# A change to a kernel

A Trainium2 kernel in raw Bass. Each change is traced through the code before it is run; then its result is given, and at the end why.

## The inputs

From the reference program:

~~~python
D_MODEL = 1024
BATCH = 1
SEQ = 512
DEPTH = 2
HALF = D_MODEL // 2
HGRN_HEADS = 4
HGRN_DIM = HALF // HGRN_HEADS
HGRN_CHUNK = 64
FOX_HEADS = 8
FOX_DIM = HALF // FOX_HEADS
LRU_WIDTH = HALF
LRU_BLOCKS = 8
LRU_BLOCK_DIM = LRU_WIDTH // LRU_BLOCKS
LRU_C = 8.0
CONV_WIDTH = 4
SB_HEADS = 8
SB_DIM = HALF // SB_HEADS
Q_BLOCK = 128
D_FF = -(-8 * D_MODEL // (3 * 256)) * 256
N_EVEN = (DEPTH + 1) // 2
N_ODD = DEPTH // 2
ALPHA = (2 * DEPTH) ** 0.25
BETA = (8 * DEPTH) ** -0.25
EVEN_IN = 7 * HALF + FOX_HEADS
ODD_IN = 2 * LRU_WIDTH + 3 * HALF
EPS = 1e-5
MLA_HEADS = 4
MLA_Q_LORA = 384
MLA_KV_LORA = 256
MLA_NOPE_DIM = 128
MLA_ROPE_DIM = 64
MLA_V_DIM = 128
MLA_WIDTH = MLA_HEADS * MLA_V_DIM
ROPE_THETA = 10000.0
MLSTM_HEADS = 4
MLSTM_HEAD_DIM = 64
MLSTM_WIDTH = MLSTM_HEADS * MLSTM_HEAD_DIM
MLSTM_CONV = 5
MLSTM_CHUNK = 64
FNET_GROUPS = 4
FNET_GROUP_DIM = 64
FNET_WIDTH = FNET_GROUPS * FNET_GROUP_DIM
MIX_WIDTH = MLA_WIDTH + MLSTM_WIDTH + FNET_WIDTH
def setup_inputs(seed=0):
    out = dict(first_inputs(seed))
    for name, value in second_inputs(seed + 1).items():
        if name != "x":
            out[name + "_2"] = value
    return out
def setup_inputs(seed=0):
    import zlib
    import numpy as np
    out = dict(_drawn_inputs(seed))
    spreads = {}
    factors = {'ev_fox_bf': 200.0,
     'hgrn_lb': 5.236,
     'ev_hgrn_norm_g': 8.0,
     'od_conv_b': 2.778,
     'od_gate_a_b': 8.0,
     'od_gate_x_b': 8.0,
     'ffn1_norm_2': 4.626,
     'mix_norm_2': 2.941,
     'mla_q_norm_2': 8.0,
     'mla_kv_norm_2': 8.0,
     'mlstm_conv_b_2': 3.094,
     'mlstm_i_bias_2': 8.0,
     'mlstm_head_norm_2': 22.623,
     'mlstm_skip_2': 8.0,
     'fnet_b_2': 14.085,
     'ffn2_norm_2': 6.132,
     'ple_gate_norm_2': 27.598,
     'ple_post_norm_2': 19.202,
     'final_norm_2': 21.867}
    for name, (base, spread) in spreads.items():
        noise = np.random.default_rng([zlib.crc32(name.encode()), seed]).standard_normal(out[name].shape)
        drawn = base * np.exp(spread * noise) if base else spread * noise
        out[name] = __import__('jax').numpy.asarray(drawn.astype(out[name].dtype))
    for name, factor in factors.items():
        out[name] = (out[name] * factor).astype(out[name].dtype)
    return out
~~~

## The kernel

This version passes the check below. Parts that the changes do not touch are left out, as marked.

~~~python
from collections import namedtuple
from contextlib import ExitStack, contextmanager
import numpy as np
import concourse.bass as bass
from concourse import mybir
F32 = mybir.dt.float32
F32R = mybir.dt.float32r
BF16 = mybir.dt.bfloat16
I32 = mybir.dt.int32
ACT = mybir.ActivationFunctionType
ALU = mybir.AluOpType
AX = mybir.AxisListType
P = 128
T = 512
NB = T // P
D = 1024
DT = D // P
HALF_T = 4
# ... lines 19 to 24 left out
HEADS = 8
HD = 64
MLA_HEADS = 4
# ... lines 28 to 64 left out
class WeightStream:
# ... lines 66 to 77 left out
    def fetch(self, sp, S, jobs, start=0):
# ... lines 79 to 94 left out
    def high(self, act, S, off, k, u, size):
# ... lines 96 to 99 left out
        self.nc.scalar.copy(self.hi[:, j % 2, 0:size], self.raw[:, s, 0:size]).then_inc(S.high_ready, 1)
# ... lines 101 to 106 left out
    def first(self, part, eng, S, ready):
# ... lines 108 to 111 left out
    def next(self, part, eng, S, off, k, u, lead=1):
# ... lines 113 to 130 left out
class Input:
# ... lines 132 to 159 left out
    def on_act(self, nc, C, act, S, ring):
# ... lines 161 to 163 left out
        for t in range(self.ready, self.tiles):
# ... lines 165 to 172 left out
            else:
                nc.scalar.copy(hi[:, t, :], self.scaled_tile(ring, t)).then_inc(S.x_high, 1)
# ... lines 175 to 209 left out
class Statistics:
    SEMS = " squared sq_added h_added row_sums stat_step var_ready centred taken stats_done table_in"
    def __init__(self, C, kind, eps, x=None, rstd=None, ahead=False):
# ... lines 213 to 233 left out
    def end_pe(self, nc, C, pe, S, h_done, h_done0, squares, sq_sum, h_sum):
# ... lines 235 to 247 left out
        if layer:
            for t in range(CENTRED, DT):
                nc.tensor.matmul(centred(C, t), C.ident, C.h[:, t, :], start=True, stop=False)
# ... lines 251 to 269 left out
    def end_act(self, nc, C, act, S, jobs=0):
# ... lines 271 to 286 left out
        mm = nc.tensor.matmul(bank[:, :], C.ident_bf, C.con_bf[:, :, :], start=True, stop=True)
# ... lines 288 to 327 left out
    def end_act(self, nc, C, act, S, jobs=0):
# ... lines 329 to 332 left out
def rstd_chain(nc, C, act, S, bank):
    act.wait_ge(S.row_sums, 1)
    nc.scalar.activation(C.rstd[:, :], bank[:, :], ACT.Ln, bias=C.eps[EPS_2]).then_inc(S.logged, 1)
    act.wait_ge(S.logged, 1)
# ... lines 337 to 339 left out
def linear_stage(nc, C, segments, source=None, stats=None, finish=None, side=None):
# ... lines 341 to 355 left out
def linear_block(nc, C, segments, jobs, source, stats, finish, side, ring, squares, sq_sum, h_sum):
    W = C.W
    xhi, xlo = source.into if source and source.into else (C.xhi, C.xlo)
    with stage(nc, LINEAR + (side.SEMS if side else "")) as S, nc.Block() as block:
# ... lines 360 to 368 left out
        def _(pe):
# ... lines 370 to 379 left out
            for g in segments:
# ... lines 381 to 403 left out
                else:
                    if seen_tok:
                        pe.wait_ge(S.evacuated_tok, NB * seen_tok)
                    for i in range(g.jobs):
                        pe.wait_ge(S.low_ready, g.off + i + 1)
                        for b in range(NB):
                            for q in range(g.kt):
# ... lines 411 to 415 left out
                                first, last = kt == 0, kt == g.jobs * g.kt - 1
                                mm = three(nc, out, xs, w, first, last)
# ... lines 418 to 431 left out
        def consume(eng, who, part):
            W.first(part, eng, S, S.high_ready if who == "act" else S.low_ready)
# ... lines 434 to 513 left out
def to_tiles(nc, dst, first=0, tiles=1, scale=1.0, func=ACT.Copy):
    def write(act, S, k, u, t, psum):
        at = first + tiles * u + t + tiles * 4 * k
        return nc.scalar.activation(dst[:, bass.ds(at, 1), :], psum[:, :], func, scale=scale)
    return write
def to_token_rows(nc, dst):
    def write(dve, S, b, psum):
        return nc.vector.tensor_copy(dst[:, b, :], psum)
# ... lines 522 to 544 left out
def ffn_stage(nc, C, keep, scale, source, stats):
# ... lines 546 to 548 left out
    with ExitStack() as ctx:
# ... lines 550 to 553 left out
        with stage(nc, "multiplied high_ready low_ready gate_ready hid_ready hid_high hid_low "
# ... lines 555 to 591 left out
            def _(act):
# ... lines 593 to 597 left out
                def up(k, u):
# ... lines 599 to 605 left out
                    else:
                        act.wait_ge(S.hid_ready, u // 2 + 3 + 2 * k)
                        nc.scalar.copy(hhi[:, bass.ds(u // 2 + 2 * k, 1), :],
# ... lines 609 to 640 left out
            def _(dve):
                dve.sem_inc(S.hid_ready, 2)
                W.first(W.low, dve, S, S.low_ready)
# ... lines 644 to 680 left out
def rms_ffn_stage(nc, C, scale, gain=None, summed=None, after=None, p_dram=None):
# ... lines 682 to 685 left out
    with ExitStack() as ctx:
        hhi = ctx.enter_context(sbuf(nc, "hidden_high", [P, FT, T], F32R))
        hlo = ctx.enter_context(sbuf(nc, "hidden_low", [P, FT, T], F32R))
        with stage(nc, "multiplied high_ready low_ready x_high x_low row_sums table_in logged rstd_in "
# ... lines 690 to 731 left out
            def _(act):
# ... lines 733 to 742 left out
                def up(k, u):
# ... lines 744 to 750 left out
                    else:
                        act.wait_ge(S.hid_ready, u // 2 + 3 + 2 * k)
                        nc.scalar.copy(hhi[:, bass.ds(u // 2 + 2 * k, 1), :],
# ... lines 754 to 817 left out
def second_in_stage(nc, C, L, prj, mv, mix, lat_hi, lat_lo, M, qs, kn, v):
# ... lines 819 to 835 left out
    if True:
        rq = (C.sq_sum[:, :], C.sq_last[:, :])
        with stage(nc, "multiplied high_ready low_ready evacuated evacuated_tok tiled row_sums table_in logged "
# ... lines 839 to 916 left out
            def _(act):
# ... lines 918 to 920 left out
                for j in range(jobs):
                    if j < jobs - 1:
                        W.job(W.high, act, S, j + 2)
                    if j == 0:
                        act.wait_ge(S.row_sums, 2)
                        nc.scalar.activation(C.rstd[:, :], C.bank[6][:, :], ACT.Ln,
                                             bias=C.eps[EPS_2]).then_inc(S.logged, 1)
                        nc.scalar.activation(x_col, C.bank[7][:, 0:NB], ACT.Ln,
                                             bias=C.eps[EPS_2]).then_inc(S.logged, 1)
                        act.wait_ge(S.logged, 2)
# ... lines 931 to 948 left out
                    if j == gates_job + 1:
                        act.wait_ge(S.evacuated, 4 + gates_job + 1)
                        nc.scalar.copy(kr[0:HD, :], prj[0:HD, 11, :]).then_inc(S.k_copied, 1)
                        nc.scalar.copy(kr[HD:P, :], prj[0:HD, 11, :]).then_inc(S.k_copied, 1)
# ... lines 953 to 988 left out
            def _(dve):
# ... lines 990 to 1012 left out
                def convolve(t):
# ... lines 1014 to 1017 left out
                    src, dst = prj[:, 5 + t, :], M.xc[:, t, :]
                    def tap(j):
                        return C.par("m_conv_w", 10 * L + 2 * j + t)
                    chain(nc.vector.tensor_scalar(dst, src, tap(2), C.par("m_conv_b", 2 * L + t), ALU.mult, ALU.add))
                    for n, j in enumerate((0, 1, 3, 4)):
                        s = j - 2
                        o, i = (slice(-s, T), slice(0, T + s)) if s < 0 else (slice(0, T - s), slice(s, T))
                        ins = nc.vector.scalar_tensor_tensor(dst[:, o], src[:, i], tap(j), dst[:, o], ALU.mult,
# ... lines 1026 to 1043 left out
                def sum_halves(g):
                    dve.wait_ge(S.evacuated, 4 + 11 + g)
                    first, second = mix[:, 1 + g, 0:T // 2], mix[:, 1 + g, T // 2:]
                    nc.vector.tensor_tensor(prj[:, 9 + g, 0:T // 2], first, second, ALU.add).then_inc(S.halved, 1)
                    nc.vector.tensor_tensor(prj[:, 9 + g, T // 2:], first, second, ALU.subtract).then_inc(S.halved, 1)
# ... lines 1049 to 1062 left out
                for j in range(jobs):
# ... lines 1064 to 1109 left out
                    if j in n_of:
                        n, tiles = n_of[j], 4 if j == kn_job else 3
                        dst, r = ([kn[:, t, :] for t in range(4)], rq[1]) if j == kn_job else (
                            q_tile[3 * (j - uq):], rq[0])
                        dve.wait_ge(S.lat_rstd, 2)
                        for t in range(tiles):
# ... lines 1116 to 1120 left out
                            nc.vector.tensor_tensor(dst[t], C.bank[(n + t) % 4][:, :], r,
# ... lines 1122 to 1164 left out
                mm = nc.tensor.matmul(C.bank[6][:, :], C.ones_mean, sq[:, t, :], start=t == 0,
                                      stop=t == DT - 1)
            mm.then_inc(S.summed, 1)
def final_norm_stage(nc, C, out):
    with sbuf(nc, "result", [P, DT, T], F32) as res, stage(nc, "scaled stored") as S, \
            nc.Block() as block:
        @block.vector
        def _(dve):
            for t in range(DT):
                nc.vector.scalar_tensor_tensor(res[:, t, :], C.h[:, t, :], C.par("final_norm", t),
                                               C.rstd[:, :], ALU.mult, ALU.mult).then_inc(S.scaled, 1)
        @block.sync
        def _(sp):
            for t in range(0, DT, 2):
                sp.wait_ge(S.scaled, t + 2)
                sp.dma_start(out[:, t:t + 2, :], res[:, t:t + 2, :]).then_inc(S.stored, 16)
# ... lines 1181 to 1187 stand in the diff
    with ExitStack() as ctx:
        def sb(name, shape):
# ... lines 1190 to 1196 stand in the diff
        inv = sb("inv_total", [P, n_units])
        with stage(nc, "scored top_ready bias_ready exp_done turned turned_used summed_v inv_ready "
                       "normed o_turned o_used" + (side.SEMS if side else "")) as S, nc.Block() as block:
            @block.tensor
            def _(pe):
                for n in range(n_units + 3):
                    if side:
                        side.on_pe(nc, C, pe, S, n)
                    if n < n_units:
                        if n >= 2:
                            pe.wait_ge(S.exp_done, n - 1)
                        scores(pe, C.bank[n % 2], units[n][1], units[n][0],
                               keys(n)).then_inc(S.scored, 1)
                    m = n - 1
                    if 0 <= m < n_units:
                        pe.wait_ge(S.exp_done, m + 1)
                        if m >= 2:
                            pe.wait_ge(S.turned_used, m - 1)
                        for b in range(keys(m) // P):
                            mm = nc.tensor.transpose(C.bank[2 + m % 2][:, b * P:(b + 1) * P],
                                                     probs[:, m % 2, b * P:(b + 1) * P], C.ident)
                        mm.then_inc(S.turned, 1)
                    m = n - 2
                    if 0 <= m < n_units:
                        pe.wait_ge(S.turned_used, m + 1)
                        if m >= 2:
                            pe.wait_ge(S.normed, m - 1)
                        h = units[m][1]
                        nk = keys(m) // P
                        tile = h * width // P * P
                        for b in range(nk):
                            mm = nc.tensor.matmul(C.bank[4 + m % 2][:, 0:P],
                                                  probs_t[:, m % 2, b * P:(b + 1) * P],
                                                  v[:, b, tile:tile + P],
# ... lines 1231 to 1245 stand in the diff
            def _(act):
                for n in range(n_units + 4):
                    if n < n_units:
                        act.wait_ge(S.bias_ready, n + 1)
                        if n >= 2:
                            act.wait_ge(S.turned, n - 1)
                        nc.scalar.activation(probs[:, n % 2, 0:keys(n)], C.bank[n % 2][:, 0:keys(n)],
                                             ACT.Exp, bias=bias[:, n:n + 1], scale=scale,
                                             accum_out=total[:, n:n + 1]).then_inc(S.exp_done, 1)
# ... lines 1255 to 1266 stand in the diff
                    if n < n_units:
                        dve.wait_ge(S.scored, n + 1)
                        nc.vector.tensor_reduce(top[:, n:n + 1], C.bank[n % 2][:, 0:keys(n)], AX.X,
                                                ALU.max).then_inc(S.top_ready, 1)
                        dve.wait_ge(S.top_ready, n + 1)
                        nc.vector.tensor_scalar(bias[:, n:n + 1], top[:, n:n + 1], -scale, None,
                                                ALU.mult).then_inc(S.bias_ready, 1)
                    m = n - 1
                    if 0 <= m < n_units:
                        dve.wait_ge(S.turned, m + 1)
                        if m >= 2:
                            dve.wait_ge(S.summed_v, m - 1)
                        nc.vector.tensor_copy(probs_t[:, m % 2, 0:keys(m)],
# ... lines 1280 to 1286 stand in the diff
                        dve.wait_ge(S.summed_v, m + 1)
# ... lines 1288 to 1294 stand in the diff
                        side.on_dve(nc, C, dve, S, n)
def hgrn_stage(nc, C, prj, kk, va, masks):
    with ExitStack() as ctx:
        def sb(name, shape):
            return ctx.enter_context(sbuf(nc, name, shape, F32))
        NL = LEVELS + 1
        N = HALF_T * NL
        more = sb("level_inputs", [P, NL - 4, T])
        X = [C.ring[:, i, :] if i < 4 else more[:, i - 4, :] for i in range(NL)]
        masked = sb("masked", [P, 3, T])
        eb, qd = C.sq_sum, C.sq_last
        kht = sb("k_to_end_t", [P, NB - 1, P])
        state = sb("state", [P, NB - 1, P])
        norm = C.rstd
        level_mask = [C.ident] + [masks[:, l, :] for l in range(LEVELS)]
        q = [prj[:, h, :] for h in range(HALF_T)]
        b = [prj[:, 4 + h, :] for h in range(HALF_T)]
        g = [prj[:, 8 + h, :] for h in range(HALF_T)]
        k = [kk[:, h, :] for h in range(HALF_T)]
# ... lines 1314 to 1317 left out
        with stage(nc, "table_in diff_ready decay_ready eb_ready k_ready q_ready qd_ready level_done masked_ready "
                       "level_used turned copied state_done state_ready o_done squared var logged rstd_ready "
                       "y_ready") as S, nc.Block() as block:
            @block.scalar
            def _(act):
# ... lines 1323 to 1328 left out
                def rstd(h):
                    act.wait_ge(S.var, h + 1)
                    nc.scalar.activation(norm[:, :], C.bank[4][:, :], ACT.Ln, scale=1.0 / P,
                                         bias=C.eps[EPS]).then_inc(S.logged, 1)
                    act.wait_ge(S.logged, h + 1)
# ... lines 1334 to 1336 left out
                for m in range(N):
# ... lines 1338 to 1341 left out
                    else:
                        first, second = halves(X[i], i)
                        nc.scalar.activation(first, first, ACT.Exp, scale=-1.0).then_inc(S.decay_ready, 1)
                        nc.scalar.activation(second, second, ACT.Exp).then_inc(S.decay_ready, 1)
                    if i == 3:
# ... lines 1347 to 1349 left out
                        nc.scalar.copy(kht[:, :, :], C.bank[4][:, 0:(NB - 1) * P].rearrange(
# ... lines 1351 to 1361 left out
            def _(dve):
# ... lines 1363 to 1441 left out
                normed(HALF_T - 2)
            @block.tensor
            def _(pe):
# ... lines 1445 to 1463 left out
                def variance(h):
                    pe.wait_ge(S.squared, h + 1)
                    pe.wait_ge(S.copied, min(h + 2, HALF_T))
                    nc.tensor.matmul(C.bank[4][:, :], C.ones, norm[:, :], start=True,
                                     stop=True).then_inc(S.var, 1)
                for n in range(N):
# ... lines 1470 to 1482 left out
                    if l == 0:
# ... lines 1484 to 1486 left out
                        if h >= 2:
                            pe.wait_ge(S.logged, h - 1)
                        for c in range(NB - 1):
                            mm = nc.tensor.transpose(C.bank[4][:, c * P:(c + 1) * P], X[0][:, c * P:(c + 1) * P],
                                                     C.ident)
# ... lines 1492 to 1497 left out
                            mm = nc.tensor.matmul(C.bank[5][:, c * P:(c + 1) * P], kht[:, c, :],
                                                  va[:, c, h * P:(h + 1) * P], start=True, stop=True)
                        mm.then_inc(S.state_done, 1)
                    if n >= 2:
                        add_level(n - 2)
                    if h and l == 6:
                        variance(h - 1)
                add_level(N - 2)
                add_level(N - 1)
                keep_warm(nc, C, C.bank[0], 10)
class HgrnEnd:
    SEMS = " squared var logged rstd_ready y_step high low"
    SPLIT = (9, 12, 15, 18)
    def __init__(self, prj):
        self.prj, self.q, self.g = prj, prj[:, HALF_T - 1, :], prj[:, 8 + HALF_T - 1, :]
    def on_act(self, nc, C, act, S, n):
        norm = C.rstd[:, :]
        if n == 1:
            nc.scalar.activation(norm, C.bank[7][:, :], ACT.Square).then_inc(S.squared, 1)
        if n == 4:
            act.wait_ge(S.var, 1)
            nc.scalar.activation(norm, C.bank[6][:, :], ACT.Ln, scale=1.0 / P, bias=C.eps[EPS]).then_inc(S.logged, 1)
            act.wait_ge(S.logged, 1)
            nc.scalar.activation(norm, norm, ACT.Exp, scale=-0.5).then_inc(S.rstd_ready, 1)
        if n in self.SPLIT:
            t = self.SPLIT.index(n)
            act.wait_ge(S.y_step, 2)
            nc.scalar.copy(C.xhi[:, t, :], self.prj[:, t, :]).then_inc(S.high, 1)
    def on_pe(self, nc, C, pe, S, n):
# ... lines 1527 to 1535 stand in the diff
            nc.vector.scalar_tensor_tensor(self.q, C.bank[7][:, :], C.par("hgrn_norm"), C.rstd[:, :], ALU.mult,
                                           ALU.mult).then_inc(S.y_step, 1)
            dve.wait_ge(S.y_step, 1)
            nc.vector.tensor_tensor(self.q, self.q, self.g, ALU.mult).then_inc(S.y_step, 1)
        if n - 1 in self.SPLIT:
            t = self.SPLIT.index(n - 1)
            dve.wait_ge(S.high, t + 1)
            nc.vector.tensor_tensor(C.xlo[:, t, :], self.prj[:, t, :], C.xhi[:, t, :].bitcast(F32),
                                    ALU.subtract).then_inc(S.low, 1)
class DecaySide:
    SEMS = (" masks_in eps_set zeroed warmed set dve_step lb_in lb_exp negated plus f_ready logs_ready scanned biased mag expd logd low "
            "summed fox_high fox_low")
    NEGATED, PLUS, LOGS, SCAN, FOX = 7, 12, 14, 16, 21
    def __init__(self, nc, ctx, work, prj, kk, masks, c_parts):
        self.prj, self.kk, self.masks, self.c_parts = prj, kk, masks, c_parts
        self.lb = work.enter_context(sbuf(nc, "lb", [P, HALF_T], F32))
        self.oml = work.enter_context(sbuf(nc, "one_minus_lb", [P, HALF_T], F32))
        self.lbt = work.enter_context(sbuf(nc, "lb_work", [P, 5, HALF_T], F32))
        self.w = work.enter_context(sbuf(nc, "fox_w", [HEADS, 2, T], F32))
# ... lines 1555 to 1585 left out
    def on_act(self, nc, C, act, S, j):
# ... lines 1587 to 1597 left out
        if j == self.LOGS:
            act.wait_ge(S.f_ready, HALF_T)
            nc.scalar.activation(prj[:, 4:8, :], prj[:, 4:8, :], ACT.Ln).then_inc(S.logs_ready, 1)
        w = self.w[:, 0, :]
        if j == self.FOX + 1:
            act.wait_ge(S.biased, 1)
            nc.scalar.activation(w, prj[0:HEADS, 20, :], ACT.Abs).then_inc(S.mag, 1)
# ... lines 1605 to 1609 left out
        if j == self.FOX + 4:
            act.wait_ge(S.summed, 1)
            act.wait_ge(S.set, 9)
            nc.scalar.copy(self.c_parts[0:HEADS, :], self.w[:, 1, :]).then_inc(S.fox_high, 1)
    def on_dve(self, nc, C, dve, S, j):
# ... lines 1615 to 1636 left out
        if j == 3:
            dve.wait_ge(S.warmed, 1)
            nc.vector.tensor_copy(C.con_bf[:, 0:3, :], C.masks[:, :, :]).then_inc(S.set, 1)
            nc.vector.tensor_copy(C.ident_bf, C.ident).then_inc(S.set, 1)
# ... lines 1641 to 1644 left out
            nc.vector.tensor_copy(C.ident_fox[0:8, :], C.ident[0:8, 0:8]).then_inc(S.set, 1)
            nc.vector.tensor_copy(C.ident_fox[64:72, :], C.ident[0:8, 0:8]).then_inc(S.set, 1)
            nc.vector.tensor_copy(C.ident_parts[0:8, :], C.ident[0:8, 0:8]).then_inc(S.set, 1)
            nc.vector.tensor_copy(C.ident_parts[32:40, :], C.ident[0:8, 0:8]).then_inc(S.set, 1)
        if j == self.NEGATED + 1:
            dve.wait_ge(S.negated, 1)
            for h in range(HALF_T):
                chain(nc.vector.tensor_scalar(kk[:, h, :], kk[:, h, :], oml[:, h:h + 1], None, ALU.mult))
        if j == self.PLUS + 1:
            dve.wait_ge(S.plus, 1)
            for h in range(HALF_T):
# ... lines 1656 to 1658 left out
        if self.SCAN <= j < self.SCAN + HALF_T:
# ... lines 1660 to 1663 left out
        f, c = prj[0:HEADS, 20, :], self.w[:, 1, :]
        if j == self.FOX:
            dve.wait_ge(S.evacuated, 4 + 21)
            nc.vector.tensor_scalar(f, f, C.par("fox_bf")[0:HEADS, :], None, ALU.add).then_inc(S.biased, 1)
# ... lines 1668 to 1674 left out
        if j == self.FOX + 5:
            dve.wait_ge(S.fox_high, 1)
            nc.vector.tensor_tensor(self.c_parts[64:72, :], c, self.c_parts[0:HEADS, :].bitcast(F32),
                                    ALU.subtract).then_inc(S.fox_low, 1)
def even_layer(nc, C):
    with ExitStack() as ctx:
        def sb(name, shape):
            return ctx.enter_context(sbuf(nc, name, shape, F32))
# ... lines 1683 to 1685 left out
        kk = sb("hgrn_k", [P, HALF_T, T])
# ... lines 1687 to 1698 left out
        def scores(pe, bank, h, qb, keys):
            r, t = slice(HD * (h % 2), HD * (h % 2) + HD), h // 2
            nc.tensor.matmul(bank[:, 0:keys], C.pick_fox(h), c_parts[:, 0:keys], start=True, stop=False)
            nc.tensor.matmul(bank[:, qb * P:keys], C.ident_bf, C.mask_after, start=False, stop=False)
            return nc.tensor.matmul(bank[:, 0:keys], prj[r, 12 + t, qb * P:(qb + 1) * P],
                                    prj[r, 16 + t, 0:keys], start=False, stop=True)
        softmax_attention_stage(nc, C, HEADS, HD, scores, vb, prj, 4, True, 1.0, HgrnEnd(prj))
        linear_stage(nc, C, [feature(DT, residual(nc, C, ALPHA, 1.0), "dve")],
                     source=Input("plain", prj, DT, ready=4), stats=Statistics(C, "layer", EPS, ahead=True))
class LruSide:
# ... lines 1709 to 1711 left out
    def __init__(self, nc, ctx, prj, gates):
        def sb(name, shape):
            return ctx.enter_context(sbuf(nc, name, shape, F32))
        self.prj, self.gates = prj, gates
        self.wg = sb("gate_weights", [P, 8, P])
        self.xc = sb("x_conv", [P, HALF_T, T])
        self.rr = sb("r_gate", [P, HALF_T, T])
        self.ii = sb("i_gate", [P, HALF_T, T])
        self.aa = sb("a_decay", [P, HALF_T, T])
        self.lam = sb("lam_work", [P, 6, HALF_T])
# ... lines 1722 to 1730 left out
    def on_pe(self, nc, C, pe, S, j):
        t = j - self.GATES
        if 0 <= t < HALF_T:
# ... lines 1734 to 1745 left out
    def on_act(self, nc, C, act, S, j):
# ... lines 1747 to 1752 left out
        if 0 <= t < HALF_T:
# ... lines 1754 to 1759 left out
        if j == self.RATIO:
            act.wait_ge(S.r_ready, HALF_T)
            act.wait_ge(S.rate_ready, 1)
            for t in range(HALF_T):
# ... lines 1764 to 1776 left out
    def on_dve(self, nc, C, dve, S, j):
# ... lines 1778 to 1783 left out
        if 0 <= t < HALF_T:
# ... lines 1785 to 1812 left out
        if 0 <= t < HALF_T:
# ... lines 1814 to 1820 left out
        if 0 <= t < HALF_T:
# ... lines 1822 to 1832 left out
def stick_breaking_stage(nc, C, prj, v):
    widths = [T - b * P for b in range(NB)]
    at = [sum(widths[:b]) for b in range(NB)]
# ... lines 1836 to 1838 left out
    with ExitStack() as ctx:
        def sb(name, shape, dtype=F32):
            return ctx.enter_context(sbuf(nc, name, shape, dtype))
# ... lines 1842 to 1846 left out
        with stage(nc, "minus_set z_done mag_ready exp_done log_done soft_ready sp_masked high_ready "
# ... lines 1848 to 1851 left out
            def _(pe):
                def z(h):
# ... lines 1854 to 1856 left out
                    for i, a, n, blocks in pieces:
                        for b in blocks:
                            col = place[b][1]
                            mm = nc.tensor.matmul(bank(h, i)[:, col:col + widths[b]],
                                                  prj[r, 12 + t, b * P:(b + 1) * P], prj[r, 8 + t, b * P:],
                                                  start=b == blocks[0], stop=True, skip_group_check=True)
                        mm.then_inc(S.z_done, 1)
                def less_r(h):
                    for m, (i, a, n, blocks) in enumerate(pieces):
                        pe.wait_ge(S.low_ready, 3 * h + m + 1)
                        for b in blocks:
# ... lines 1868 to 1892 left out
                for h in range(HEADS):
# ... lines 1894 to 1896 left out
                    if h + 2 < HEADS:
                        z(h + 2)
                keep_warm(nc, C, C.bank[0], 4)
                weigh(HEADS - 1)
            @block.scalar
            def _(act):
                load_table(nc, LN_EXP_TABLE)
                nc.scalar.copy(minus[:, 0, :], C.minus_from).then_inc(S.minus_set, 1)
                nc.scalar.copy(minus[:, 1, :], C.minus_ones).then_inc(S.minus_set, 1)
                def exp_term(h):
                    if h >= 2:
                        act.wait_ge(S.low_ready, 3 * (h - 1))
                    for m, (i, a, n, blocks) in enumerate(pieces):
# ... lines 1910 to 1912 left out
                    for m, (i, a, n, blocks) in enumerate(pieces):
# ... lines 1914 to 1916 left out
                def log_term(h):
                    for m, (i, a, n, blocks) in enumerate(pieces):
# ... lines 1919 to 1923 left out
                for h in range(HEADS):
                    if h + 1 < HEADS:
                        exp_term(h + 1)
                        log_term(h + 1)
                    for m, (i, a, n, blocks) in enumerate(pieces):
# ... lines 1929 to 1935 left out
            def _(dve):
# ... lines 1937 to 1941 left out
                def split(t):
                    if t >= HALF_T:
                        dve.wait_ge(S.o_copied, 2 * (t - HALF_T) + 2)
# ... lines 1945 to 1949 left out
                for h in range(HEADS):
                    for m, (i, a, n, blocks) in enumerate(pieces):
# ... lines 1952 to 1957 left out
                    for m, (i, a, n, blocks) in enumerate(pieces):
                        dve.wait_ge(S.sp_masked, NB * h + (2, 3, 4)[m])
                        nc.vector.tensor_copy(hi[:, a:a + n], soft[:, h % 2, a:a + n]).then_inc(S.high_ready, 1)
                    for m, (i, a, n, blocks) in enumerate(pieces):
# ... lines 1962 to 1968 left out
                copy_out(HEADS - 2)
                copy_out(HEADS - 1)
            @block.gpsimd
            def _(pool):
                for h in range(HEADS):
                    for m, (i, a, n, blocks) in enumerate(pieces):
                        pool.wait_ge(S.soft_ready, 3 * h + m + 1)
                        for b in blocks:
# ... lines 1977 to 1981 left out
        def sb(name, shape):
            return ctx.enter_context(sbuf(nc, name, shape, F32))
# ... lines 1984 to 2013 left out
        at = slice(b % 2 * 2 * P, (b % 2 + 1) * 2 * P)
# ... lines 2015 to 2021 left out
def mla_stage(nc, C, L, M, prj, mix, qs, kn, v):
    G = 2 * ML_HEADS
    scale = (P + HD) ** -0.5
    units = [(qb, h) for qb in range(NB) for h in range(MLA_HEADS)]
    N = len(units)
    probs, probs_t, o_rows = C.sq, prj[:, 0:2, :], prj[:, 5:7, :]
# ... lines 2028 to 2035 left out
    with ExitStack() as ctx:
        top, bias, total, inv = (ctx.enter_context(sbuf(nc, name, [P, N], F32))
                                 for name in ("top", "exp_bias", "total", "inv_total"))
        with stage(nc, "scored top_ready bias_ready exp_done turned turned_used summed_v inv_ready normed o_turned "
                       "o_used maps_in k_maps_in parts_zero ga_high gm_high ga_split gm_split channels_done z_copied "
# ... lines 2041 to 2043 left out
            def _(sp):
                first = 8 + 8 * L
                sp.dma_start(sw_q, C.small_dram[:, first:first + 4, :]).then_inc(S.maps_in, 16)
                sp.wait_ge(S.gm_split, 1)
                sp.dma_start(sw_k, C.small_dram[:, first + 4:first + 6, :]).then_inc(S.k_maps_in, 16)
# ... lines 2049 to 2053 left out
            def _(pe):
# ... lines 2055 to 2065 left out
                def task(k):
# ... lines 2067 to 2083 left out
                    elif k == COLS:
                        for d in range(2):
                            for b in range(NB):
                                mm = nc.tensor.transpose(bank[:, (d * NB + b) * G:(d * NB + b + 1) * G],
                                                         M.fsum[:, d, b * P:(b + 1) * P], C.ident[0:G, 0:G])
# ... lines 2089 to 2095 left out
                for n in range(N + 3):
                    if n < N:
                        qb, h = units[n]
                        r = slice(HD * (h % 2), HD * (h % 2) + HD)
                        at = slice(qb * P, (qb + 1) * P)
# ... lines 2101 to 2107 left out
                    if 0 <= m < N:
# ... lines 2109 to 2111 left out
                        for b in range(NB):
                            mm = nc.tensor.transpose(C.bank[2 + m % 2][:, b * P:(b + 1) * P],
                                                     probs[:, m % 2, b * P:(b + 1) * P], C.ident)
                        mm.then_inc(S.turned, 1)
                    m = n - 2
                    if 0 <= m < N:
# ... lines 2118 to 2120 left out
                        h = units[m][1]
# ... lines 2122 to 2127 left out
                    if m >= 0 and units[m][1] == MLA_HEADS - 1:
                        qb = units[m][0]
                        pe.wait_ge(S.normed, m + 1)
                        if qb:
                            pe.wait_ge(S.o_used, qb)
                        for f in range(HALF_T):
                            mm = nc.tensor.transpose(C.bank[6][:, f * P:(f + 1) * P],
                                                     o_rows[:, qb % 2, f * P:(f + 1) * P], C.ident)
                        mm.then_inc(S.o_turned, 1)
# ... lines 2137 to 2140 left out
            def _(act):
                def task(k):
# ... lines 2143 to 2147 left out
                    if K <= k < COLS:
                        act.wait_ge(S.mapped, ML_HEADS + k - K + 1)
                        for i in range(2):
                            nc.scalar.copy(M.k_pair[0:HD, 2 * (k - K) + i, :],
# ... lines 2152 to 2156 left out
                for n in range(N + 4):
# ... lines 2158 to 2164 left out
                    if n < 2:
                        act.wait_ge(S.parts_zero, n + 1)
                        dst, src, done = ((gm_parts, M.gm, S.gm_high) if n else (ga_parts, M.ga, S.ga_high))
                        nc.scalar.copy(dst[0:G, :, :], src).then_inc(done, 1)
                    task(n - 2)
                    m = n - 4
                    if m >= 0 and units[m][1] == MLA_HEADS - 1:
                        qb = units[m][0]
                        act.wait_ge(S.o_turned, qb + 1)
                        nc.scalar.copy(mix[:, 0:HALF_T, qb * P:(qb + 1) * P],
                                       C.bank[6][:, :].rearrange("p (f q) -> p f q", q=P)).then_inc(S.o_used, 1)
            @block.vector
            def _(dve):
# ... lines 2178 to 2199 left out
                for n in range(N + 2):
# ... lines 2201 to 2228 left out
                    if 0 <= m < N:
                        qb, h = units[m]
# ... lines 2231 to 2234 left out
                        if qb >= 2:
                            dve.wait_ge(S.o_turned, qb - 1)
                        nc.vector.tensor_scalar(o_rows[:, qb % 2, h * P:(h + 1) * P],
# ... lines 2238 to 2240 left out
def mlstm_stage(nc, C, L, M, prj, mix):
# ... lines 2242 to 2254 left out
    with ExitStack() as ctx:
# ... lines 2256 to 2258 left out
        with stage(nc, "v_set v_copied products gated exp_done weighted block_used num_out den_in den_step "
                       "den_max h_step h_ready dft_in positions_done y_copied y_done out_done") as S, nc.Block() as block:
            @block.sync
            def _(sp):
                first = 14 + 8 * L
                sp.dma_start(dft[:, :, :, :], C.dft_dram).then_inc(S.dft_in, 16)
                sp.dma_start(fw, C.small_dram[:, first:first + 2, :]).then_inc(S.dft_in, 16)
# ... lines 2266 to 2332 left out
            def _(act):
# ... lines 2334 to 2338 left out
                def fnet(s):
                    for g in (1, 0):
                        if s == Y[g]:
                            act.wait_ge(S.positions_done, 2 - g)
                            nc.scalar.copy(y[g][:, :].rearrange("p (m two) -> p two m", two=2),
# ... lines 2344 to 2367 left out
            def _(dve):
# ... lines 2369 to 2388 left out
                for i, (dst, src) in enumerate(zip(M.by_parity(v), M.v_in)):
                    half = slice(HD, P) if i else slice(0, HD)
                    nc.vector.tensor_copy(dst[:, :, :, half], src).then_inc(S.v_copied, 1)
# ... lines 2392 to 2409 left out
def second_out_stage(nc, C, L, prj, mix, M):
# ... lines 2411 to 2414 left out
    after = Handover(rms(C, "ffn2_norm", L))
# ... lines 2416 to 2418 left out
    with ExitStack() as ctx:
        hi = ctx.enter_context(sbuf(nc, "mix_high", [P, DT, T], F32R))
        lo = ctx.enter_context(sbuf(nc, "mix_low", [P, DT, T], F32R))
        with stage(nc, "multiplied high_ready low_ready tiled x_high x_low num_out den_in den_step h_step h_ready "
                       "sq_ready var table_in logged rstd_ready skipped y_step residual_done squared sq_added "
# ... lines 2424 to 2433 left out
            def _(pe):
                pe.sem_inc(S.multiplied, 2)
                keep_warm(nc, C, C.bank[0], 9)
                for j in range(DT):
                    pe.wait_ge(S.low_ready, j + 1)
                    if j == 6:
                        pe.wait_ge(S.logged, 2)
# ... lines 2441 to 2469 left out
            def _(act):
                def high(k):
                    nc.scalar.copy(hi[:, k, :], mix[:, k, :]).then_inc(S.x_high, 1)
# ... lines 2473 to 2485 left out
                for j in range(jobs):
# ... lines 2487 to 2490 left out
                    if j == 4:
                        for p in range(2):
                            act.wait_ge(S.var, p + 1)
                            nc.scalar.activation(rs[:, p, :], C.bank[6 + p][:, :], ACT.Ln,
                                                 bias=C.eps[EPS_2]).then_inc(S.logged, 1)
                        for p in range(2):
                            act.wait_ge(S.logged, p + 1)
                            nc.scalar.activation(rs[:, p, :], rs[:, p, :], ACT.Exp, scale=-0.5).then_inc(S.rstd_ready, 1)
                    if j == 6:
                        for t in range(2):
                            act.wait_ge(S.y_step, 3 * t + 3)
# ... lines 2502 to 2517 left out
            def _(dve):
# ... lines 2519 to 2537 left out
                def gated(t):
                    dve.wait_ge(S.rstd_ready, t + 1)
                    dve.wait_ge(S.sq_ready, t + 1)
                    nc.vector.scalar_tensor_tensor(num[:, 0, t, :], num[:, 0, t, :],
                                                   C.par("head_norm", 2 * L + t), rs[:, t, :], ALU.mult,
                                                   ALU.mult).then_inc(S.y_step, 1)
                    dve.wait_ge(S.y_step, 3 * t + 1)
                    nc.vector.tensor_tensor(num[:, 0, t, :], num[:, 0, t, :], xc[:, t, :],
                                            ALU.add).then_inc(S.y_step, 1)
                    dve.wait_ge(S.y_step, 3 * t + 2)
                    nc.vector.tensor_tensor(mix[:, 4 + t, :], num[:, 0, t, :], prj[:, 7 + t, :],
                                            ALU.mult).then_inc(S.y_step, 1)
# ... lines 2550 to 2575 left out
                for t in range(2):
                    dve.wait_ge(S.y_step, 3 * t + 3)
# ... lines 2578 to 2590 left out
def ple_stage(nc, C, L, last):
    W = C.W
    after = Handover(None)
# ... lines 2594 to 2596 left out
    with ExitStack() as ctx:
        def sb(name, shape, dtype=F32):
            return ctx.enter_context(sbuf(nc, name, shape, dtype))
# ... lines 2600 to 2603 left out
        with stage(nc, "multiplied high_ready low_ready p_high p_low e_even e_odd gate_out row_sums table_in logged rstd_in "
# ... lines 2605 to 2641 left out
            def _(act):
                def square_e(t):
                    act.wait_ge(S.e_odd if t % 2 else S.e_even, t // 2 + 1)
                    if t == DT - 1:
                        dst = e_last[:, :]
                    else:
                        dst = e_sq[:, t % 4, :]
                        if t >= 4:
                            act.wait_ge(S.e_added, max(1, t - 4))
                    nc.scalar.activation(dst, e[:, t, :], ACT.Square).then_inc(S.e_squared, 1)
# ... lines 2652 to 2656 left out
                for t in range(2):
                    nc.scalar.copy(p_hi[:, t, :], p_raw[:, t, :]).then_inc(S.p_high, 1)
                W.job(W.high, act, S, 1)
                nc.scalar.activation(C.spare[:, 1:2], C.eps[EPS], ACT.Ln).then_inc(S.table_in, 1)
                for j in range(jobs):
                    if j < jobs - 1:
                        W.job(W.high, act, S, j + 2)
                    if j < DT:
                        if j % 2:
                            act.wait_ge(S.multiplied, j + 3)
                            nc.scalar.copy(e[:, j, :], C.bank[j % 4][:, :]).then_inc(S.e_odd, 1)
                        square_e(j)
                    else:
                        t = j - DT
                        if t == 0:
                            act.wait_ge(S.row_sums, 1)
                            nc.scalar.activation(C.rstd[:, :], C.bank[6][:, :], ACT.Ln,
                                                 bias=C.eps[EPS_2]).then_inc(S.logged, 1)
                            act.wait_ge(S.row_sums, 2)
                            nc.scalar.activation(rstd_e[:, :], C.bank[7][:, :], ACT.Ln,
                                                 bias=C.eps[EPS_2]).then_inc(S.logged, 1)
                            act.wait_ge(S.logged, 2)
# ... lines 2679 to 2746 left out
def second_layer(nc, C, L):
    rms_ffn_stage(nc, C, 0.5, gain=rms(C, "ffn1_norm", L), summed=None if L else 6,
                  after=Handover(rms(C, "mix_norm", L)))
    with ExitStack() as ctx:
        def sb(name, shape, dtype=F32):
            return ctx.enter_context(sbuf(nc, name, shape, dtype))
# ... lines 2753 to 2755 left out
        with ExitStack() as inner:
# ... lines 2757 to 2760 left out
            M = Mlstm(C, prj, mv, mix, lat_hi, lat_lo, z_more, cols)
            with ExitStack() as heads:
                qs, kn, v = (heads.enter_context(sbuf(nc, name, shape, F32)) for name, shape in (
                    ("mla_q", [P, HALF_T, T]), ("mla_k", [P, HALF_T, T]), ("mla_v", [P, NB, T])))
# ... lines 2765 to 2768 left out
    rms_ffn_stage(nc, C, 0.5, summed=SUM_BANK, after=Handover(rms(C, "ple_gate_norm", L)), p_dram=C.p_dram[L, :, :, :])
    ple_stage(nc, C, L, L == 1)
def layer_norm(C, layer, which):
    at = 16 * layer + 8 * which
# ... lines 2773 to 2776 left out
def program(nc, x, stream, params, consts, small, dft, levels, p, pos, out, sizes, param_at, const_at):
    STALE.clear()
    with ExitStack() as ctx:
        C = Core()
        C.bank = [ctx.enter_context(nc.psum_tensor(f"bank{i}", [P, T], F32)) for i in range(8)]
        C.h = ctx.enter_context(sbuf(nc, "h", [P, DT, T], F32))
# ... lines 2783 to 2785 left out
        C.spare = ctx.enter_context(sbuf(nc, "spare", [P, 2], F32))
        C.eps = {EPS: eps[:, 0:1], EPS_2: eps[:, 1:2]}
        C.small_dram, C.dft_dram, C.level_dram, C.p_dram, C.pos_dram = small, dft, levels, p, pos
        C.par = lambda name, at=0, n=1: par[:, param_at[name] + at:param_at[name] + at + n]
        def const(name, n=P):
            return con[:, const_at[name]:const_at[name] + n]
        C.ident, C.ones, C.minus_ones = const("ident"), const("ones"), const("minus_ones")
        C.ones_mean = const("ones_mean")
        C.minus_from, C.keep_before, C.rotate = const("minus_from"), const("keep_before"), const("rotate")
        C.dft_channels = const("dft_channels", 2 * P)
        C.ones_row = C.ones[0:8, 0:1].to_broadcast([8, T])
        con_bf = ctx.enter_context(sbuf(nc, "consts_bf", [P, 4, P], BF16))
        C.mask_after, C.mask_under, C.mask_upto, C.ident_bf = (con_bf[:, n, :] for n in range(4))
        ident_parts = ctx.enter_context(sbuf(nc, "ident_parts", [40, 8], F32R))
        C.ident_fox = ctx.enter_context(sbuf(nc, "ident_fox", [72, 8], F32R))
        C.rstd_col = ctx.enter_context(sbuf(nc, "rstd_columns", [P, 2 * NB], F32))
        C.pick_fox = lambda h: C.ident_fox[:, h:h + 1].to_broadcast([72, P])
        C.pick_parts = lambda h: ident_parts[:, h:h + 1].to_broadcast([40, P])
        C.head_mean = const("head_mean")
        C.W = WeightStream(nc, ctx, stream, sizes)
        C.xhi = ctx.enter_context(sbuf(nc, "x_high", [P, DT, T], F32R))
        C.xlo = ctx.enter_context(sbuf(nc, "x_low", [P, DT, T], F32R))
        C.rstd = ctx.enter_context(sbuf(nc, "rstd", [P, T], F32))
        C.sq = ctx.enter_context(sbuf(nc, "sq_sum_and_last", [P, 2, T], F32))
        C.sq_sum, C.sq_last = C.sq[:, 0, :], C.sq[:, 1, :]
        C.ring = ctx.enter_context(sbuf(nc, "hidden_and_gated", [P, 4, T], F32))
        C.p_in = ctx.enter_context(nc.semaphore("p_in"))
        first_block = ctx.enter_context(ExitStack())
        C.mean = first_block.enter_context(sbuf(nc, "mean", [P, T], F32))
        C.masks = first_block.enter_context(sbuf(nc, "masks", [P, 3, P], F32))
        C.con_bf, C.ident_parts = con_bf, ident_parts
        C.x_in = [ctx.enter_context(nc.semaphore(f"x_in{t}")) for t in range(DT)]
        C.consts_in = ctx.enter_context(nc.semaphore("consts_in"))
        C.x_dram, C.params_dram, C.consts_dram, C.par_all, C.con_all, C.eps_all = x, params, consts, par, con, eps
# ... lines 2820 to 2826 left out
        C.cos = ctx.enter_context(sbuf(nc, "rope_cos", [P, T], F32))
        C.sin = ctx.enter_context(sbuf(nc, "rope_sin", [P, T], F32))
# ... lines 2829 to 2843 left out
def wide(w, at, width=P):
    out = np.zeros((w[0].shape[0], width), w[0].dtype)
# ... lines 2846 to 2853 left out
    both = [j for pair in zip(feature_jobs(gate), feature_jobs(up)) for j in pair]
    return both + feature_jobs(down, kt_job=DOWN)
def pack_stream(i):
# ... lines 2857 to 2859 left out
    q, f, v, g, qb, kb, vb = cut
    jobs = []
    for a in (q, f, g, qb, kb, wide([w[:, 7 * H:]], [0])):
# ... lines 2863 to 2914 left out
    at, n = {}, 0
    for name, a in parts:
        at[name] = n
        n += a.shape[1]
    return np.ascontiguousarray(np.concatenate([a for _, a in parts], axis=1)), at
def constants():
    r, c = np.mgrid[0:P, 0:P]
    one = np.ones((P, P))
    parts = [("ident", r == c), ("ones", one), ("ones_mean", one / D),
# ... lines 2924 to 2948 left out
    con, at = join([(n, np.asarray(a, np.float32)) for n, a in parts])
# ... lines 2950 to 2991 left out
~~~

## The check

Each version is built for the chip and then run in the instruction-level simulator with its race detector on. The run must end, and the outputs must be finite and agree with the reference within bounds. A version can fail by a data race, a semaphore race, a deadlock, NaN or inf, wrong values, a read of memory that it has not written, or a refusal by the build. The simulator fills memory that was never written with NaN and refuses most reads of bytes that still belong to an earlier tile. The race detector takes semaphore waits and drains, with what follows from them, as order. Queue order serves between TensorE's matmuls and transposes, except in the row-tile case below; on another engine it does not order a compute instruction's write after an earlier compute instruction's read, whatever the distance. It also counts as data races, when nothing orders them, two engines on one PSUM bank and 32-partition quadrant, reads included; two matmuls from different row tiles of one tiling mode into one bank and quadrant; and two Pool instructions in which different Q7 cores both read or both write the same 16 partitions, the cores being counted from each operand's start partition. A wait on an engine's compute instruction covers its earlier compute instructions. Most reads of SBUF or PSUM bytes last written under another tensor's name are refused, padding included.

## Change 1, to the kernel above

~~~diff
--- before.py
+++ after.py
@@ -1181,7 +1181,8 @@
             sp.wait_ge(S.stored, 16 * DT // 2)
 def softmax_attention_stage(nc, C, heads, width, scores, v, dst, dst0, causal, scale, side=None):
     blocks = range(NB - 1, -1, -1) if causal else range(NB)
-    units = [(qb, h) for qb in blocks for h in range(heads)]
+    per = P // width
+    units = [(qb, h) for first in range(0, heads, per) for qb in blocks for h in range(first, first + per)]
     n_units = len(units)
     def keys(n):
         return (units[n][0] + 1) * P if causal else T
@@ -1190,7 +1191,7 @@
             return ctx.enter_context(sbuf(nc, name, shape, F32))
         probs = sb("probs", [P, 2, T])
         probs_t = sb("probs_t", [P, 2, T])
-        o_rows = sb("o_rows", [P, 2, HALF_T * P])
+        o_rows = sb("o_rows", [P, 2, P])
         top = sb("top", [P, n_units])
         bias = sb("exp_bias", [P, n_units])
         total = sb("total", [P, n_units])
@@ -1231,15 +1232,13 @@
                                                   start=b == 0, stop=b == nk - 1)
                         mm.then_inc(S.summed_v, 1)
                     m = n - 3
-                    if m >= 0 and units[m][1] == heads - 1:
-                        i = m // heads
+                    if m >= 0 and m % per == per - 1:
+                        i = m // per
                         pe.wait_ge(S.normed, m + 1)
                         if i >= 2:
                             pe.wait_ge(S.o_used, i - 1)
-                        for f in range(HALF_T):
-                            mm = nc.tensor.transpose(C.bank[6 + i % 2][:, f * P:(f + 1) * P],
-                                                     o_rows[:, i % 2, f * P:(f + 1) * P], C.ident)
-                        mm.then_inc(S.o_turned, 1)
+                        nc.tensor.transpose(C.bank[4 + i % 2][:, 2 * P:3 * P], o_rows[:, i % 2, :],
+                                            C.ident).then_inc(S.o_turned, 1)
                     if n >= n_units:
                         keep_warm(nc, C, C.bank[0], (2, 2, 6)[n - n_units])
             @block.scalar
@@ -1255,12 +1254,11 @@
                     if side:
                         side.on_act(nc, C, act, S, n)
                     m = n - 4
-                    if m >= 0 and units[m][1] == heads - 1:
-                        qb, i = units[m][0], m // heads
+                    if m >= 0 and m % per == per - 1:
+                        (qb, h), i = units[m], m // per
                         act.wait_ge(S.o_turned, i + 1)
-                        nc.scalar.copy(dst[:, dst0:dst0 + HALF_T, qb * P:(qb + 1) * P],
-                                       C.bank[6 + i % 2][:, :].rearrange("p (f q) -> p f q", q=P)
-                                       ).then_inc(S.o_used, 1)
+                        nc.scalar.copy(dst[:, dst0 + h // per, qb * P:(qb + 1) * P],
+                                       C.bank[4 + i % 2][:, 2 * P:3 * P]).then_inc(S.o_used, 1)
             @block.vector
             def _(dve):
                 for n in range(n_units + 2):
@@ -1280,7 +1278,7 @@
                                               C.bank[2 + m % 2][:, 0:keys(m)]).then_inc(S.turned_used, 1)
                     m = n - 2
                     if 0 <= m < n_units:
-                        i, h = m // heads, units[m][1]
+                        i, h = m // per, units[m][1]
                         dve.wait_ge(S.exp_done, m + 1)
                         nc.vector.reciprocal(inv[:, m:m + 1], total[:, m:m + 1]).then_inc(S.inv_ready, 1)
                         dve.wait_ge(S.inv_ready, m + 1)
@@ -1288,7 +1286,7 @@
                         at = h * width % P
                         if i >= 2:
                             dve.wait_ge(S.o_turned, i - 1)
-                        nc.vector.tensor_scalar(o_rows[:, i % 2, h * width:(h + 1) * width],
+                        nc.vector.tensor_scalar(o_rows[:, i % 2, at:at + width],
                                                 C.bank[4 + m % 2][:, at:at + width], inv[:, m:m + 1], None,
                                                 ALU.mult).then_inc(S.normed, 1)
                     if side:
@@ -1527,9 +1525,6 @@
         if n == 3:
             pe.wait_ge(S.squared, 1)
             nc.tensor.matmul(C.bank[6][:, :], C.ones, C.rstd[:, :], start=True, stop=True).then_inc(S.var, 1)
-        if n == HEADS + 2:
-            pe.wait_ge(S.logged, 1)
-            pe.wait_ge(S.y_step, 1)
     def on_dve(self, nc, C, dve, S, n):
         if n == 6:
             dve.wait_ge(S.rstd_ready, 1)
~~~

### Trace

1. The hunks, in order.
- `units` is reordered: `per = P // width` = 128 // 64 = 2; head pairs outermost, then `qb`, then the two heads. `n_units` stays 32.
- `o_rows` shrinks to `[P, 2, P]`.
- PE output transpose: now after every odd `m`, `i = m // per`, one transpose into `C.bank[4 + i % 2][:, 256:384]` instead of four into `C.bank[6 + i % 2]`. Semaphores `normed`, `o_used`, `o_turned`.
- ACT copy: reads `C.bank[4 + i % 2][:, 2 * P:3 * P]`, writes `dst[:, dst0 + h // per, qb block]`.
- DVE: `i = m // per`.
- DVE scaling writes `o_rows[:, i % 2, at:at + width]`.
- `HgrnEnd.on_pe` loses the waits on `logged` and `y_step` at `n == HEADS + 2`.

2. The unit order by hand. The call is causal, so `blocks` is 3, 2, 1, 0. Units 0 to 7 are (3,0), (3,1), (2,0), (2,1), (1,0), (1,1), (0,0), (0,1); unit 8 is (3,2); unit 31 is (0,7). For odd `m`, `h` is the odd head of its pair. `h // per` runs 0 to 3, so `dst` tiles are 4 to 7, as before. `i` runs 0 to 15, and `o_turned` and `o_used` each reach 16. The highest waits are `o_turned >= 16` on ACT (n = 35, m = 31, inside `range(n_units + 4)`) and the PE transpose at n = 34, inside `range(n_units + 3)`. Every count is reachable.

3. Values in `o_rows`. Unit m = 0 has `at` = 0 and writes columns 0:64 of slot 0; m = 1 has `at` = 64 and writes 64:128. `tile = h * width // P * P` is 0 for both heads, so the bank columns `at:at + width` hold that head's output. The transpose of slot 0 waits `normed >= m + 1` = 2, so both halves are written first. Is the slot overwritten early? Unit 4 (i = 2) waits `dve.wait_ge(S.o_turned, i - 1)` = 1, the transpose that read slot 0. That wait closes it.

4. Who now uses banks 4 and 5. The weighted-sum matmul writes `C.bank[4 + m % 2][:, 0:P]` at PE step n = m + 2. DVE reads `C.bank[4 + m % 2][:, at:at + width]` at its step n = m + 2. New are the PE transpose into columns 256:384 and the ACT copy out of them. All four span 128 partitions, so all four quadrants. The Trainium skill's page "PSUM — Partial Sum Buffer" states that two different engines on one bank and quadrant collide even on disjoint columns, two readers included, and that guarding must go by bank rather than address. Disjoint columns therefore settle nothing; each pair needs a wait.

5. First transpose, i = 0, m = 1, PE step n = 4, bank 4. Earlier in the same step PE issues the matmul group for unit 2, also into bank 4, ending in `mm.then_inc(S.summed_v, 1)`, which brings `summed_v` to 3. The transpose then waits `pe.wait_ge(S.normed, 2)` only. That covers the DVE reads of units 0 (bank 4) and 1 (bank 5). Question: is the DVE read of unit 2 in bank 4 ordered with this transpose into bank 4?
- DVE side: for m = 2 the printed waits are `exp_done >= 3`, `inv_ready >= 3`, `summed_v >= 3`. `i` = 1, so the `o_turned` wait is skipped. Earlier in that DVE step come `scored >= 5` and `turned >= 4`, both incremented at PE step 4 before the unit 2 matmuls, so before the transpose. `HgrnEnd.on_dve` acts first at n = 6.
- An indirect route through ACT: `exp_done >= 3` is the exp of ACT step 2, before ACT's first `o_turned` wait at step 5.
- PE side: the transpose does not wait for `normed >= 3`.
No wait orders the TensorE write and the VectorE read of bank 4. Both are released by the end of the unit 2 matmuls, so they are unordered on any schedule. This is a bank conflict.

6. First ACT copy, i = 0, ACT step n = 5: waits `o_turned >= 1`, reads bank 4. Is it ordered after the DVE read of unit 2? Earlier in the step ACT waits `bias_ready >= 6`, incremented at DVE step 5, after the unit 2 scaling at DVE step 4; a wait on an engine's compute instruction covers its earlier compute ones. This pair is closed. Against later use: PE step 6 writes unit 4 into bank 4 after `turned_used >= 5` and `normed >= 3`. It has also waited `exp_done >= 6`, but that exp precedes the copy in ACT step 5, so it does not cover the copy. `o_used` is waited only for `i >= 2`, at step 8. The unit 4 matmul into bank 4 and the ACT copy from bank 4 are unordered: a second conflict.

7. Second transpose, i = 1, m = 3, PE step 6, bank 5. It waits `normed >= 4`, covering unit 3's read of bank 5. The next bank 5 read by DVE is unit 5, after `summed_v >= 6` from PE step 7, later than the transpose. Closed. The ACT copy at step 7 reads bank 5 after `o_turned >= 2`; PE step 7 writes unit 5 into bank 5 with no `o_used` wait, and DVE then reads it. Unordered again.

8. Middle and last trips. i = 2, m = 5, PE step 8, bank 4: unit 6 was just written there, and DVE's read of unit 6 (i = 3) waits `o_turned >= 2`, not 3. The conflict of step 5 repeats for every even `i`. The last, i = 15, m = 31, bank 5, waits `normed >= 32`, and no matmul into bank 5 follows in this loop.

9. Accumulation bits. The transpose follows the finished group in TensorE queue order, and the next group opens with `start=b == 0`, so no partial sum loses its bits. Values are not spoiled this way.

10. Removed waits. They kept the old transposes out of banks 6 and 7 until `HgrnEnd` had read them. The attention loop no longer writes those banks; `keep_warm` is given bank 0, and its body is left out.

11. Deadlock. PE step 8 waits `o_used >= 1` from ACT step 5, which needs `o_turned >= 1` (PE step 4) and `bias_ready >= 6` (DVE step 5, needing PE step 5). All point backwards; no cycle forms. SBUF use shrinks, and an fp32 transpose into PSUM with an ACT read is legal.

12. Weighing. Indices, counts and values hold. The first fault met is at PE step 4: the transpose into bank 4 against the VectorE read of unit 2 in the same bank, with no ordering wait. The ACT copy against the unit 4 matmul follows. The forecast is a PSUM bank conflict reported as a data race.

Verdict before the run: it fails with a data race (chance of passing: 3 in 100).

### Result

The version failed with a data race.

~~~text
PsumBankConflict: PSUM bank conflict (core 0): DVE READ(bank4) and the earlier PE WRITE(bank4) both use PSUM bank 4, partitions 0-31, and nothing orders them: the earlier instruction is PE instruction #1083 and engine DVE is only synchronized with PE instructions through #1082.
Prior Instruction I-2371 :  PE Matmult wait:S[normed_2300]>=2 out=[dt.float32@bank4_set+256:[[512, 128], [1, 128]]] in=[dt.float32@consts_51_set:[[1280, 128], [1, 128]], dt.float32@o_rows_2287_set:[[256, 128], [1, 128]]] start_tensor_calc=True stop_tensor_calc=True is_transpose=True tile_size=(128, 128) tile_position=(0, 0)  update:S[o_turned_2301]++1
Current Instruction I-2970 : DVE TensorScalarPtr wait:S[summed_v_2298]>=3 out=[dt.float32@o_rows_2287_set+128:[[256, 128], [1, 64]]] in=[dt.float32@bank4_set:[[512, 128], [1, 64]], dt.float32@inv_total_2291_set+2:[[32, 128], [1, 1]]] op0=AluOpType.mult reverse0=False op1=AluOpType.bypass reverse1=False apply_transpose=False is_tensor_scalar_addr=False is_scalar_tensor_tensor=False is_tensor_tensor_scan=False negate_second_output=False  update:S[normed_2300]++1
~~~

## Trying a fix

Step 5 found it: the Prior Instruction is PE's transpose waiting `normed` >= 2, the Current one DVE's unit 2 read of bank 4 waiting `summed_v` >= 3. Transposes must keep to bank 5; the copy conflicts of steps 6 and 7 then need an `o_used` wait.

~~~diff
--- before.py
+++ after.py
@@ -1225,4 +1225,6 @@
                         h = units[m][1]
                         nk = keys(m) // P
+                        if m >= per and m % per == per - 1:
+                            pe.wait_ge(S.o_used, m // per)
                         tile = h * width // P * P
                         for b in range(nk):
@@ -1238,5 +1240,5 @@
                         if i >= 2:
                             pe.wait_ge(S.o_used, i - 1)
-                        nc.tensor.transpose(C.bank[4 + i % 2][:, 2 * P:3 * P], o_rows[:, i % 2, :],
+                        nc.tensor.transpose(C.bank[4 + m % 2][:, 2 * P:3 * P], o_rows[:, i % 2, :],
                                             C.ident).then_inc(S.o_turned, 1)
                     if n >= n_units:
@@ -1259,5 +1261,5 @@
                         act.wait_ge(S.o_turned, i + 1)
                         nc.scalar.copy(dst[:, dst0 + h // per, qb * P:(qb + 1) * P],
-                                       C.bank[4 + i % 2][:, 2 * P:3 * P]).then_inc(S.o_used, 1)
+                                       C.bank[4 + m % 2][:, 2 * P:3 * P]).then_inc(S.o_used, 1)
             @block.vector
             def _(dve):
~~~

Each transpose has odd `m`, so bank 5 passes from DVE's read to transpose, ACT copy and next matmul, through `normed`, `o_turned` and `o_used`. The new risk is deadlock: PE step 5 waits for the copy of ACT step 5, which needs `bias_ready` 6, hence `scored` 6, issued earlier in PE step 5. Later steps repeat this, so no cycle forms. Left-out code leaves a small risk. Chance of passing: 90 in 100.

The patched version passed the check.

The pass bears out the reported bank 4 pair; the copy hunks were never run alone, nor the patched version on a chip. It cures the fault. PE now waits for each copy before refilling bank 5, which gives up that overlap; `o_used >= i - 1` is left redundant. "Transposes must keep to bank 5" is too strong: even `i` could stay in bank 4 behind `normed >= m + 2` and `o_used` waits.

## Why change 1 failed

The rule is in the Trainium skill's page "PSUM — Partial Sum Buffer": two engines must not use one bank and quadrant at once, even on disjoint columns. That page reports error status 1004 and wrong read data on trn2, so a run on the chip can end so when the two overlap. Before the change the transposes went to `C.bank[6 + i % 2]`, apart from the weighted sums.

The trace in hindsight. Step 5 decided it, with the waits of both instructions. Step 7 holds: "Unordered again" takes in VectorE's unit 5 read as well as the matmul. The copy of ACT step 7 comes after `bias_ready >= 8`, raised at DVE step 7; the unit 5 read stands later in that step, so that wait does not cover it, and the read waits on no `o_used`. The failing run stopped before the ACT-copy conflicts of steps 6 and 7. The patched version has no copy in bank 4, and its `o_used` wait holds back the unit 5 matmul, and with it the read. Step 10 rested on the left-out body of `keep_warm`.

To carry over. When a TensorE output is moved into spare columns of a PSUM bank already in use, list every engine's access to that bank in the same 32-partition quadrants, and find waits that order each pair from two engines. A wait on an earlier matmul's semaphore does not cover the TensorE instruction issued after it.
